# A change to a kernel

A Trainium2 kernel in raw Bass. Each change is traced through the code before it is run; then its result is given, and at the end why.

## The inputs

From the reference program:

~~~python
D_MODEL = 2048
BATCH = 1
SEQ = 256
DEPTH = 1
HEAD_DIM = 128
GRID_W = 64
Q_BLOCK = 128
EPS = 1e-6
A_HEADS = D_MODEL // (2 * HEAD_DIM)
A_KV_HEADS = A_HEADS // 4
A_GROUP = A_HEADS // A_KV_HEADS
A_ROPE_THETA = 10000.0
AXIAL_DIM = HEAD_DIM // 2
B_VDIM = 2 * HEAD_DIM
B_HEADS = D_MODEL // (2 * B_VDIM)
PARTIAL_ROPE_DIM = HEAD_DIM // 4
PARTIAL_ROPE_THETA = 500000.0
A_Q = A_HEADS * HEAD_DIM
A_KV = A_KV_HEADS * HEAD_DIM
B_QK = B_HEADS * 2 * HEAD_DIM
B_V = B_HEADS * B_VDIM
D_IN = A_Q + 2 * A_KV + 2 * B_QK + B_V
D_MIX = A_Q + B_V
D_FF = 5632
DEPTH_2 = 2
CTX_LEN = 256
POOL_WIDTH = D_MODEL // 4
CONV_WIDTH = D_MODEL // 4
NA_WIDTH = D_MODEL - POOL_WIDTH - CONV_WIDTH
MIX_WIDTH = POOL_WIDTH + NA_WIDTH + CONV_WIDTH
POOL_WINDOWS = (2, 4, 8, 16)
POOL_GROUP = POOL_WIDTH // len(POOL_WINDOWS)
NA_HEAD_DIM = 64
NA_HEADS = NA_WIDTH // NA_HEAD_DIM
NA_KH = 8
NA_KW = 16
ROPE_THETA = 10000.0
CONV_K = 31
NORM_EPS = 1e-6
LN_EPS = 1e-5
OFF_A_V = 0
def setup_inputs(seed=0):
    out = dict(first_inputs(seed))
    for name, value in second_inputs(seed + 1).items():
        if name != "x":
            out[name + "_2"] = value
    return out
def setup_inputs(seed=0):
    import zlib
    import numpy as np
    out = dict(_drawn_inputs(seed))
    spreads = {}
    factors = {'ffn1_norm': 5.081,
     'mix_norm': 3.025,
     'a_q_norm': 8.0,
     'a_k_norm': 8.0,
     'b_q_norm': 4.934,
     'b_k_norm': 4.578,
     'b_subln': 5.887,
     'ffn2_norm': 8.0,
     'out_norm': 2.875,
     'ctx_2': 2.794,
     'b_mod_2': 8.0,
     'norm_g_2': 8.0,
     'pool_scale_2': 4.243,
     'na_rpb_2': 24.703,
     'conv_dw_b_2': 57.762,
     'conv_ln_g_2': 42.021,
     'conv_ln_b_2': 64.0,
     'conv_pw_b_2': 60.247,
     'final_norm_g_2': 21.201}
    for name, (base, spread) in spreads.items():
        noise = np.random.default_rng([zlib.crc32(name.encode()), seed]).standard_normal(out[name].shape)
        drawn = base * np.exp(spread * noise) if base else spread * noise
        out[name] = __import__('jax').numpy.asarray(drawn.astype(out[name].dtype))
    for name, factor in factors.items():
        out[name] = (out[name] * factor).astype(out[name].dtype)
    return out
~~~

## The kernel

This version passes the check below. Parts that the changes do not touch are left out, as marked.

~~~python
from contextlib import ExitStack
import numpy as np
import concourse.bass as bass
from concourse import mybir
F32 = mybir.dt.float32
F32R = mybir.dt.float32r
ACT = mybir.ActivationFunctionType
ALU = mybir.AluOpType
AX = mybir.AxisListType.X
P = 128
D = 2048
KT = D // P
L = 256
CH = 512
# ... lines 15 to 17 left out
LN_EPS = 1e-5
HD = 128
# ... lines 20 to 22 left out
NA_H, NA_D = 16, 64
GRID = 64
# ... lines 25 to 29 left out
YW = L + TAPS
# ... lines 31 to 33 left out
RING = 4
# ... lines 35 to 38 left out
    rows, cols = np.floor(t / GRID).astype(np.float32), (t % GRID).astype(np.float32)
# ... lines 40 to 62 left out
FIRST_KEY = (0, 32, 96, 128)
def bias_rows(rpb):
# ... lines 65 to 69 left out
    first = np.clip(q_col - 8, 0, GRID - 16)
# ... lines 71 to 77 left out
        self.pieces, self.taken, self.groups, self.fulls, self.turns = pieces, taken, groups, fulls, turns
def build(nc, a, out, xs_dram):
    ctx = ExitStack()
    with ctx:
        sem_names = """raw0 raw1 raw2 raw3 hi_made lo_made pieces_used acc_done acc_taken tp_done tg_full tg_hi
            tg_lo ss_made var_made sd_made const_in rows_in cols_made cols_taken gate_act dve_step
             x_in0 x_in1 x_in2 x_in3 sq_made oh_hi oh_lo rope_in roped qk_ss qk_sd cg_done cg_taken s_done m_ready p_made pn_made
            o_done o_taken lam_e ob_made x4_in xs_out ctx_in c_raw c_again modg0 modg1 modd0 modd1 mod_done silu_c
            ca_const_in glu_made gates_made yt_done yt_taken pl_done pl_taken py_done py_taken pad_made
            conv_step cf_in cf_done z_made cz_done s_made pw_done yc_made na_in bias_in nil_made rot_made
            st_dve pt_done pt_taken gs_done gs_taken x4r_in fin_in y_out gate_diag rs_made cf_sd zt_done zt_taken w_made og_in s_diag sbc_done mods_made y1_made sig_made ag_made gc_made hq_made tq_done tq_taken
            vw_in cv_turned tmp_made y_made gr_made gt_done gt_taken""".split()
        S = {n: ctx.enter_context(nc.semaphore(n)) for n in sem_names}
        base = (nc.sbuf_base + 63) // 64 * 64
        top = [base]
        def at(name, offset, shape, dt=F32):
            top[0] = max(top[0], base + offset + 4 * int(np.prod(shape[1:])))
            return nc.alloc_sbuf_tensor_at(name, shape, dt, offset=base + offset)
        K1 = 1024
# ... lines 97 to 99 left out
        H = 32 * K1
        Q = 96 * K1
# ... lines 102 to 136 left out
        qkvg = at("qkvg", Q, [P, 4, 4, 2 * CH])
# ... lines 138 to 143 left out
        fgain = at("fgain", Q + 64 * K1, [P, D])
        yT = at("yT", Q + 64 * K1, [P, 4, 2, YW])
        cv = at("cv", Q + 73 * K1, [P, 4, 2 * L])
# ... lines 147 to 165 stand in the diff
        small = [Q + 106 * K1]
        def keep(name, shape, dt=F32):
            t = at(name, small[0], shape, dt)
            small[0] += (4 * int(np.prod(shape[1:])) + 31) // 32 * 32
            return t
        ident = keep("ident", [P, P])
# ... lines 172 to 175 left out
        dw = keep("dw", [P, 2, 128])
# ... lines 177 to 191 left out
        mx = keep("mx", [P, 2, 2])
# ... lines 193 to 196 left out
        bn = keep("bn", [P, 4, 6])
        mv = keep("mv", [P, 4, 2])
        sv = keep("sv", [P, 4])
# ... lines 200 to 204 left out
        acc = [ctx.enter_context(nc.psum_tensor(f"acc{i}", [P, CH], F32)) for i in range(4)]
        tp = [ctx.enter_context(nc.psum_tensor(f"tp{i}", [P, CH], F32)) for i in range(2)]
        cgw = ctx.enter_context(nc.psum_tensor("cgw", [P, 2, CH], F32))
        cg = [cgw[:, i, :] for i in range(2)]
        phases = {}
        total = [0, 0, 0, 0, 0]
        def phase(name, pieces, taken, groups, fulls=0, turns=None):
# ... lines 212 to 215 left out
        DK = FT
# ... lines 217 to 228 left out
        SEGS = [[(nm_, 2 * k, 2, 4) for k, nm_ in enumerate("qkvg")],
                [("q", 0, 2, 2), ("k", 2, 2, 4), ("v", 4, 2, 4), ("g", 6, 2, 2)]]
        NT = [4, 2]
        CA = ((10, 0), (11, 1), (0, 3), (1, 4), (12, 2))
        for ly in range(2):
# ... lines 234 to 245 left out
        TG = ((1, 0, 0, 0), (1, 1, 2, 1), (0, 0, 8, 0), (2, 0, 4, 1), (2, 1, 6, 0), (3, 0, 18, 1), (3, 1, 20, 0),
# ... lines 247 to 280 left out
        def kt_of(n):
            u, half = spot(n)
            return 2 * u + half
        def gate_at(nt, c, j):
            at_ = ((0, 8), (0, 9), (1, 3), (1, 4), (1, 7), (1, 8), (2, 3), (2, 4)) if nt == 4 else \
                ((0, 8), (1, 3), (2, 3), (3, 3))
            return [at_.index((c, j))] if (c, j) in at_ else []
        def strip_of(nt, i):
# ... lines 289 to 294 stand in the diff
            if b in (0, 3):
                return qkvg[:, 2, b // 3, cols]
            return vw1[:, cols] if b == 1 else vw2[cols.start // CH][:, cols.start % CH:cols.start % CH + cols.stop - cols.start]
        O_TURNED = (0, 1, 2, 3, 12, 13, 14, 15)
        def head_rows(nt, n):
            k = kt_of(n) - 4
            return qkvg[:, 3, 0:nt, k * P:(k + 1) * P]
# ... lines 302 to 318 left out
        def raw_piece(g):
            u, half = spot(g)
            return raw[:, u % RING, half * CH:(half + 1) * CH]
        def hi_piece(act, g):
            u, half = spot(g)
# ... lines 324 to 338 left out
        def chunk_pieces(pe, src, nt, p0, kts, bank, free, after=None, before=None, apart=False, between=None):
# ... lines 340 to 383 left out
        def bank_done(eng, ph, nt, c, t, kts=16):
# ... lines 385 to 421 left out
        def row_bc(ap, n):
            return bass.AP(tensor=ap.tensor, offset=ap.offset, ap=[[0, P], [1, n]])
# ... lines 424 to 437 left out
        def _(sp):
# ... lines 439 to 478 left out
            for ly in range(2):
# ... lines 480 to 487 left out
                for k, (c, _) in enumerate(CA):
                    if k == 2:
                        wait(sp, "acc_taken", phases[f"ca{ly}"].taken)
                        sp.dma_start(pmat[:], a["pmat"]).then_inc(S["ca_const_in"], 16)
                        sp.dma_start(wpool[:], a["w_pool_2"][ly].rearrange("g c d -> c g d")).then_inc(S["ca_const_in"], 16)
                        sp.dma_start(psc[:], row_bc(a["pool_scale_2"][ly], CH)).then_inc(S["ca_const_in"], 16)
                    if ly == 0 or k >= 2:
                        load_wide(win2[ly], ph, c, 1, k == 0, k)
                for nm_, c0, n_, _ in SEGS[ly]:
                    if nm_ == "k":
                        sp.wait_ge(S["tg_lo"], ph.groups)
                        sp.dma_start(ropn[:, 0], a["cosn"].rearrange("(t p) n -> p t n", p=P)).then_inc(S["na_in"], 16)
# ... lines 500 to 511 stand in the diff
                if ly == 0:
                    sp.dma_start(x4[:, 2:4, :], ctx_v).then_inc(S["x4r_in"], 16)
                load_wide(wout2[ly], phases[f"o2{ly}"], 0, 4, True)
            sp.wait_ge(S["y1_made"], 1)
            sp.dma_start(out_v[:, 1], x4[:, 1]).then_inc(S["y_out"], 16)
        @block.scalar
        def _(act):
            def consts():
                act.dma_start(ident[:], a["ident"]).then_inc(S["const_in"], 16)
                act.dma_start(vrow[:], a["vrows"]).then_inc(S["const_in"], 16)
            def row_consts():
                act.dma_start(brow[0:96, :], a["b_mod_2"].rearrange("l (k p) -> (l k) p", p=P)).then_inc(S["rows_in"], 16)
                for k, nm_ in enumerate(("conv_dw_b_2", "conv_ln_g_2", "conv_ln_b_2")):
                    act.dma_start(brow[96 + 8 * k:104 + 8 * k, :],
                                  a[nm_].rearrange("l (k p) -> (l k) p", p=P)).then_inc(S["rows_in"], 16)
# ... lines 527 to 593 left out
            def stream(p0, chunks, kts=16, last=False, after=None):
                for c in range(chunks):
                    for j in range(LOOK, kts + (0 if last and c == chunks - 1 else LOOK)):
                        hi_piece(act, p0 + kts * c + j)
                        if after:
                            after(c, j)
# ... lines 600 to 797 left out
            units = 0
            cgs = 12
            for ly in range(2):
                nt = NT[ly]
                z_side = (ca0_side, ca1_side)[ly]
                def ca_side(c, j, ly=ly, nt=nt, z_side=z_side):
# ... lines 804 to 820 left out
                    if (c, j) in pool_places(ly)[1]:
                        g = pool_places(ly)[1].index((c, j))
                        act.wait_ge(S["pl_done"], 4 * ly + g + 1)
                        act.activation(pdT[:, g, 0:nt * P], cg[g % 2][:, 0:nt * P], ACT.Copy).then_inc(S["pl_taken"], 1)
                for n in range(LOOK):
                    z_side(0, n)
                stream(phases[f"ca{ly}"].pieces, 5, after=ca_side)
                def gate_c(c, j, ly=ly, nt=nt):
# ... lines 829 to 860 stand in the diff
                    if kinds[u % U][1] < 2:
                        act.activation(pr[:, s, 0:NK], pr[:, s, 0:NK], ACT.Exp, bias=nm4[:, s, 0:1], scale=-1.0,
                                       accum_out=sm4[:, s, 0:1]).then_inc(S["p_made"], 1)
                    else:
                        for t in range(2):
                            cols = slice(t * L, (t + 1) * L)
                            ins = act.activation(pr[:, s, cols], pr[:, s, cols], ACT.Exp, bias=nm4[:, s, t:t + 1], scale=-1.0,
                                                 accum_out=sm4[:, s, t:t + 1])
                        ins.then_inc(S["p_made"], 1)
                def na_pt(u):
                    act.wait_ge(S["pt_done"], u0 + u + 1)
                    act.wait_ge(S["o_done"], 12 + v0 + max(u // 2 - 1, 0))
                    w = NK if kinds[u % U][1] < 2 else 2 * L
                    act.activation(pt[:, u % 4, 0:w], tp[u % 2][:, 0:w], ACT.Copy).then_inc(S["pt_taken"], 1)
                def step(g):
                    p = g // G
                    if g % G == (G - 2) and p < 7:
                        take_k(p + 1)
                    for u in (2 * g + 2, 2 * g + 3):
                        if g + 1 < 8 * G:
                            na_exp(u)
                    for u in (2 * g, 2 * g + 1):
# ... lines 883 to 889 stand in the diff
                na_pt(1)
                if G == 2:
                    take_k(1)
                na_groups(step, nt)
                units += 8 * U
                cgs += 16
# ... lines 896 to 943 left out
        def _(dve):
# ... lines 945 to 1065 left out
            def stream(ph, chunks, nt, evac, last=False, extra=None, after=None, first=0):
                for c in range(first, chunks):
                    for j in range(LOOK, 16 + (0 if last and c == chunks - 1 else LOOK)):
                        lo_piece(dve, ph.pieces + 16 * c + j)
                        if extra:
                            extra(c, j - LOOK)
                        if after:
                            after(c, j)
                    for t in range(nt):
                        bank_done(dve, ph, nt, c, t)
                        evac(c, t)
# ... lines 1077 to 1296 left out
                dve.tensor_tensor(xv, acc[2 * (c % 2) + t][:], xv, ALU.add).then_inc(S["acc_taken"], 1)
# ... lines 1298 to 1384 left out
                    dve.tensor_tensor(xv, tm3[:], xv, ALU.add).then_inc(S["acc_taken"], 1)
# ... lines 1386 to 1400 left out
            for ly in range(2):
# ... lines 1402 to 1405 left out
                    dve.tensor_copy(ca[:, CA[i][1], t], acc[first_bank(nt, i) + t][:]).then_inc(S["acc_taken"], 1)
# ... lines 1407 to 1429 left out
                ns_ = nt // 2
                def rope(c, j, ly=ly):
                    p, r = divmod(16 * c + j - LOOK, 4)
                    xv = qkvg[:, 0:2, 0:2, p * P:(p + 1) * P]
                    if r == 0:
                        dve.wait_ge(S["na_in"], 32 * (ly + 1))
                        wait(dve, "st_dve", 8 * ly + p)
                        dve.tensor_tensor(rot[:, 0], xv, ropn[:, 0].unsqueeze(1).broadcast_to([P, 2, 2, P]),
                                          ALU.mult).then_inc(S["rot_made"], 1)
                    elif r < 3:
# ... lines 1440 to 1443 left out
                            ins = dve.tensor_tensor(sh[:, i, :, :, hf, :], xh[:, i, :, :, 1 - hf, :], sn_h[:, :, :, hf, :],
                                                    ALU.mult)
                        ins.then_inc(S["rot_made"], 1)
# ... lines 1447 to 1490 stand in the diff
                        both = bass.AP(tensor=w.tensor, offset=w.offset, ap=[w.ap[0], [2 * NA_H * NB - first, 2], [1, NB]])
                        dve.tensor_tensor_reduce(pr[:, s, 0:NK].rearrange("p (s n) -> p s n", n=NB),
                                                 acc[e][:, 0:NK].rearrange("p (s n) -> p s n", n=NB), both, -1.0, 3e38,
                                                 ALU.add, ALU.min, nm4[:, s, 0:1]).then_inc(S["m_ready"], 1)
                    else:
                        for k in range(2):
                            cols = slice(k * L, (k + 1) * L)
                            ins = dve.tensor_tensor_reduce(pr[:, s, cols], acc[e][:, cols], nil, -1.0, 3e38, ALU.add, ALU.min,
                                                           nm4[:, s, k:k + 1])
                        ins.then_inc(S["m_ready"], 1)
# ... lines 1501 to 1506 stand in the diff
                    for k in range(n):
                        gv = qkvg[:, 3, t + k, g // G * P:(g // G + 1) * P].rearrange("p (e d) -> p e d", d=NA_D)
                        ins = dve.tensor_tensor(gv, gv, rr4[:, s:s + 2, k:k + 1].broadcast_to([P, 2, NA_D]), ALU.mult)
                    ins.then_inc(S["gr_made"], 1)
                def na_out(g):
                    t = kinds[2 * g % U][1]
                    n = 2 if t == 2 else 1
                    cols = slice(g % 2 * L, g % 2 * L + n * P)
                    block = qkvg[:, 3, t:t + n, g // G * P:(g // G + 1) * P]
                    dve.wait_ge(S["gt_done"], v0 + g + 1)
                    dve.tensor_copy(block, tok_tiles(acc[3][:, cols])).then_inc(S["gt_taken"], 1)
                    dve.wait_ge(S["o_done"], 12 + v0 + g + 1)
                    dve.wait_ge(S["gt_taken"], v0 + g + 1)
                    dve.tensor_tensor(block, tok_tiles(acc[2][:, cols]), block, ALU.mult).then_inc(S["o_taken"], 1)
                def step(g):
                    p = g // G
                    na_gate(g - 1)
                    if g % G == (G - 2) and p < 7:
                        take_q(p + 1)
                    for u in (2 * g + 2, 2 * g + 3):
# ... lines 1527 to 1560 stand in the diff
                    take_q(1)
                na_groups(step, nt)
                units += 8 * U
                def o_low(n, ly=ly, nt=nt):
                    dve.wait_ge(S["tg_hi"], phases[f"mx{ly}"].groups + n + 1)
                    high, low = (h[:, kt_of(n), 0:nt * P] for h in hT)
                    if n in O_TURNED:
                        dve.tensor_tensor(low, o_bank(nt, O_TURNED.index(n)), high.bitcast(F32),
                                          ALU.subtract).then_inc(S["tg_lo"], 1)
                    else:
                        dve.tensor_tensor(tok_tiles(low), head_rows(nt, n), tok_tiles(high.bitcast(F32)),
                                          ALU.subtract).then_inc(S["tg_lo"], 1)
                for n in range(LOOK):
                    o_low(n)
                def add_gated(i, t, ly=ly, nt=nt):
                    cols = bass.ds(i * CH, CH)
# ... lines 1577 to 1586 left out
                    dve.tensor_tensor(xv, tm2[:, t % 2], xv, ALU.add).then_inc(S["acc_taken"], 1)
# ... lines 1588 to 1635 left out
        def _(pe):
            def fill(bank, n):
                for _ in range(n):
                    pe.matmul(bank[:, 0:2 * P], ones[:], dw[:].rearrange("p a n -> p (a n)"), start=True, stop=True)
# ... lines 1640 to 1668 left out
            def gate_up(ph, nph, gates, turn):
# ... lines 1670 to 1679 left out
                for c in range(FC):
                    p0 = ph.pieces + 32 * c
                    for j in range(32):
                        kt, half = spot(j)
# ... lines 1684 to 1686 left out
                        for t in range(2):
# ... lines 1688 to 1695 left out
                            if kt == KT - 1:
                                pe.wait_ge(S["lo_made"], p0 + j + 1)
                                last = mm_low(pe, acc[2 * half + t][:], h1[0][:, kt, t * P:(t + 1) * P],
# ... lines 1699 to 1701 left out
                        if kt < KT - 1:
                            pe.wait_ge(S["lo_made"], p0 + j + 1)
                            for t in range(2):
                                last = mm_low(pe, acc[2 * half + t][:], h1[0][:, kt, t * P:(t + 1) * P],
# ... lines 1706 to 1712 left out
            def down_proj(ph, gates, u_turn, after, apart=False):
# ... lines 1714 to 1719 left out
                for c in range(4):
                    def free(t, c=c):
                        if c == 0:
                            pe.wait_ge(S["gate_act"], gates + 2 * FC)
                        else:
                            pe.wait_ge(S["acc_taken"], ph.taken + 2 * (c - 2) + t + 1)
# ... lines 1726 to 1741 stand in the diff
                        wait(pe, "acc_taken", ph.taken + 2 * (c - 2) + t + 1)
                    def used(h, kt, t, c=c):
                        if c == 0 and ready and (h, t) == (0, 0):
                            ready(kt)
                        return src(h, kt, t)
# ... lines 1747 to 1750 left out
            def hT_tile(h, kt, t):
# ... lines 1752 to 1755 left out
            pe.transpose(acc[0][:, 0:NV], vrow[:], ident[0:NV, 0:NV]).then_inc(S["cols_made"], 1)
# ... lines 1757 to 1781 left out
            def heads_turn(g):
                pos, half, _, bank = TG[g]
# ... lines 1784 to 1944 left out
            units, cgs = 0, 12
            for ly in range(2):
                nt = NT[ly]
                def ca_side(c, j, ly=ly, nt=nt):
                    if ly:
                        ca1_side(c, j)
                    if (c, j) == (2, 13) or (c, j) == (3, 3):
                        c0 = 0 if c == 2 else 2
# ... lines 1953 to 1973 left out
                    if c == 4 and j in ((4, 5, 10, 11) if ly == 0 else (9, 10)):
# ... lines 1975 to 1979 left out
                        for g in range(4):
                            ins = pe.matmul(cg[t % 2][:, g * P:(g + 1) * P], pdT[:, g, t * P:(t + 1) * P], wpool[:, g, :],
                                            start=True, stop=True)
# ... lines 1983 to 2030 stand in the diff
                        pe.wait_ge(S["cg_taken"], cgs + 2 * pair + 2)
                    pe.wait_ge(S["m_ready"], 16 + u0 + 2 * g)
                    q, kk = Tq[pair % 2], Tk[pair % 2]
                    for e, half in ((0, 0), (1, 1), (0, 1), (1, 0)) if t < 2 else ():
                        r, q0, k0 = slice(e * NA_D, (e + 1) * NA_D), t * P + half * 64, FIRST_KEY[2 * t + half]
                        pe.matmul(acc[e][half * 64:half * 64 + 64, 0:P], q[r, q0:q0 + 64], kk[r, k0:k0 + P], start=True,
# ... lines 2037 to 2048 left out
                def na_turn(u):
                    pe.wait_ge(S["p_made"], 16 + u0 + u + 1)
                    pe.wait_ge(S["pt_taken"], max(u0 + u - 1, 0))
                    for j in range(3 if kinds[u % U][1] < 2 else 4):
                        src = pr[:, u % 4, j * P:(j + 1) * P] if kinds[u % U][1] < 2 else \
# ... lines 2054 to 2056 left out
                def na_gate(g):
                    t, c0 = kinds[2 * g % U][1], g % 2 * L
# ... lines 2059 to 2064 left out
                def na_values(g):
                    t, c0 = kinds[2 * g % U][1], g % 2 * L
                    w, local = (P, 1) if t < 2 else (L, 0)
                    pe.wait_ge(S["pt_taken"], u0 + 2 * g + 2)
                    cols = [pair_cols(0, g // G, e * NA_D, NA_D) for e in range(2)]
# ... lines 2070 to 2074 left out
                    if g == 0 and local:
                        pe.wait_ge(S["vw_in"], 96 * (ly + 1))
# ... lines 2077 to 2082 left out
                def step(g):
                    p = g // G
                    if g % G == (G - 2) and p < 7:
                        staged(p + 1)
                    if g + 1 < 8 * G:
                        na_scores(g + 1)
                    for u in (2 * g, 2 * g + 1):
                        if g < 8 * G:
# ... lines 2091 to 2110 stand in the diff
                    staged(1)
                na_groups(step, nt)
                units += 8 * U
                cgs += 16
                pe.wait_ge(S["pt_taken"], units)
                ring = 8 // nt
                def o_turn(n, ly=ly, nt=nt, ring=ring):
# ... lines 2118 to 2122 left out
                    for t in range(nt):
                        src = ya[:, t, kt * P:(kt + 1) * P] if kt < 4 else gC[:, t, (kt - 12) * P:(kt - 11) * P]
# ... lines 2125 to 2161 left out
        def _(pool):
# ... lines 2163 to 2196 left out
            for ly in range(2):
# ... lines 2198 to 2202 left out
                if ly == 1:
                    pool.wait_ge(S["conv_step"], 132)
                    pool.wait_ge(S["tg_full"], phases["n41"].fulls + 16 + 6)
                pool.memset(yT[:, :, :, 0:PAD], 0.0).then_inc(S["pad_made"], 1)
# ... lines 2207 to 2219 stand in the diff
                        pool.dma_start(xs_v[:, :, c * CH:(c + 1) * CH], x4[:, 0:2, c * CH:(c + 1) * CH])\
                            .then_inc(S["xs_out"], 16)
            pool.wait_ge(S["tg_lo"], phases["o21"].groups)
            pool.dma_start(fgain[:], row_bc(a["final_norm_g_2"], D)).then_inc(S["fin_in"], 16)
def kinds_of(nt):
    return [(e, t) for t in ((0, 1, 2) if nt == 4 else (0, 1)) for e in range(2)]
def kernel(**inputs):
# ... lines 2227 to 2235 left out
    arrays.update(cosa=cosa, sina=sina, cosb=cosb, sinb=sinb, cosn=cosn, sinn=sinn, pmat=pool_matrices(),
                  ident=np.eye(P, dtype=np.float32))
# ... lines 2238 to 2245 left out
~~~

## The check

Each version is built for the chip and then run in the instruction-level simulator with its race detector on. The run must end, and the outputs must be finite and agree with the reference within bounds. A version can fail by a data race, a semaphore race, a deadlock, NaN or inf, wrong values, a read of memory that it has not written, or a refusal by the build. The simulator fills memory that was never written with NaN and refuses most reads of bytes that still belong to an earlier tile.

## Change 1, to the kernel above

~~~diff
--- before.py
+++ after.py
@@ -147,19 +147,19 @@
         ya = at("ya", Q + 83 * K1, [P, 4, CH])
         gC = at("gC", Q + 91 * K1, [P, 4, CH])
         dg = at("dg", Q + 83 * K1, [P, 2, CH])
-        Tq = [at("Tq0", H + 4 * K1, [P, CH]), at("Tq1", H, [P, CH])]
-        Tk = [at("Tk0", H + 6 * K1, [P, CH]), at("Tk1", H + 2 * K1, [P, CH])]
+        Tq = [at("Tq0", Q + 64 * K1, [P, CH]), at("Tq1", Q + 68 * K1, [P, CH])]
+        Tk = [at("Tk0", Q + 66 * K1, [P, CH]), at("Tk1", Q + 70 * K1, [P, CH])]
         rot = at("rot", Q + 99 * K1, [P, 2, 2, 2, P])
         vw1 = at("vw1", Q + 99 * K1, [P, 2 * CH])
         vw2 = [at("vw2a", Q + 103 * K1, [P, CH]), at("vw2b", Q + 81 * K1, [P, CH])]
         pr = at("pr", H + 8 * K1, [P, 4, CH])
         pt = at("pt", H + 31 * K1, [P, 4, CH])
         ropn = at("ropn", Q + 81 * K1, [P, 2, 2, P])
-        rn = at("rn", H + 18 * K1, [P, 2, 2, P])
-        zb = at("zb", H + 31 * K1, [P, 2, CH])
-        sT = at("sT", H + 35 * K1, [P, 2, CH])
-        cpw = at("cpw", H + 23 * K1, [P, 4, CH])
-        cpb = at("cpb", H + 21 * K1, [P, CH])
+        rn = at("rn", Q + 101 * K1, [P, 2, 2, P])
+        zb = qkvg[:, 3, :, CH:2 * CH]
+        sT = at("sT", Q + 64 * K1, [P, 4, CH])
+        cpw = at("cpw", Q + 73 * K1, [P, 4, CH])
+        cpb = at("cpb", Q + 99 * K1, [P, CH])
         ball = at("ball", H + 39 * K1, [P, NA_H * 6 * GRID + L])
         bias = ball[:, 0:NA_H * 6 * GRID].rearrange("p (h n) -> p h n", n=6 * GRID)
         nil = ball[:, NA_H * 6 * GRID:]
@@ -289,6 +289,16 @@
             return (i % 2, i // 2) if nt == 4 else (0, i)
         def o_bank(nt, k):
             return tp[k % 2][:] if nt == 4 else (tp[0], tp[1], acc[2], acc[3])[k % 4][:, 0:L]
+        def side_bank(ly, t):
+            return (cg[0], cg[1], tp[0], tp[1])[t] if ly == 0 else tp[t]
+        def taps_of(ly, p):
+            if p >= 64:
+                return (32 + p,) if p < 96 else ()
+            if ly == 0:
+                return range((3 * p + 1) // 2, (3 * p + 4) // 2)
+            return (p,) if p < 32 else (2 * p - 32, 2 * p - 31)
+        def piece_of(ly, first, t):
+            return first + (2 if ly else 1) * t
         def by_columns(c, nt):
             return yT[:, c].rearrange("p s n -> p (s n)")[:, 0:nt * P]
         def v_window(b, cols):
@@ -500,12 +510,6 @@
                         sp.dma_start(ropn[:, 1], a["sinn"].rearrange("(t p) n -> p t n", p=P)).then_inc(S["na_in"], 16)
                     load_wide(win2[ly], phases[f"s{ly}{nm_}"], c0 + 2, n_)
                 ahead(wout2[ly], phases[f"o2{ly}"], 0)
-                last = phases[f"mx{ly}"]
-                sp.wait_ge(S["pieces_used"], last.pieces)
-                sp.dma_start(cpw[:], a["conv_pw_2"][ly].rearrange("(k p) n -> p k n", p=P)).then_inc(S["cf_in"], 16)
-                sp.dma_start(cpb[:], row_bc(a["conv_pw_b_2"][ly:ly + 1, :], CH)).then_inc(S["cf_in"], 16)
-                for h in range(0, NA_H, 4):
-                    sp.dma_start(bias[:, h:h + 4, :], a["rpbx"][ly, :, h:h + 4, :]).then_inc(S["bias_in"], 16)
                 sp.wait_ge(S["o_taken"], o_total(ly + 1))
                 sp.wait_ge(S["xs_out"], XS_OUT[ly])
                 sp.dma_start(x4[:, 0:2, :], xs_v).then_inc(S["x4r_in"], 16)
@@ -829,32 +833,46 @@
                     if c == 0 and 5 <= j < 5 + nt:
                         act.wait_ge(S["acc_taken"], phases[f"ca{ly}"].taken + 5 * nt)
                         act.activation(gC[:, j - 5], ca[:, 2, j - 5], ACT.Silu).then_inc(S["gc_made"], 1)
-                for k, (nm_, _, n_, _) in enumerate(SEGS[ly]):
-                    stream(phases[f"s{ly}{nm_}"].pieces, n_, after=gate_c if k == 0 else None)
-                for c in range(4):
+                k0 = 4 if ly else 0
+                def turn_columns(c, ly=ly, nt=nt):
                     act.wait_ge(S["conv_step"], 132 * ly + 129 + c)
                     act.activation(by_columns(c, nt).rearrange("p (s n r) -> p s r n", r=4, n=GRID),
                                    cv[:, c, 0:nt * P].rearrange("p (s r n) -> p s r n", r=4, n=GRID),
                                    ACT.Copy).then_inc(S["cv_turned"], 1)
-                U = 6 if nt == 4 else 4
-                u0, v0, kinds = units, units // 2, kinds_of(nt)
-                act.wait_ge(S["acc_taken"], phases[f"mx{ly}"].taken)
-                act.activation(qkvg[:, 3, 0:nt], qkvg[:, 3, 0:nt], ACT.Silu).then_inc(S["gates_made"], 1)
-                act.wait_ge(S["z_made"], (5 if ly else 0) + 1)
-                act.activation(sv[:, 0:nt], sv[:, 0:nt], ACT.Sqrt).then_inc(S["cf_sd"], 1)
-                for t in range(nt):
-                    k = (4 if ly else 0) + t
-                    act.wait_ge(S["cz_done"], k + 1)
-                    if t >= 2:
-                        act.wait_ge(S["pw_done"], k - 1)
+                def conv_silu(t, ly=ly, k0=k0):
+                    act.wait_ge(S["cz_done"], k0 + t + 1)
                     for c in range(4):
-                        ins = act.activation(sT[:, t % 2, c * P:(c + 1) * P], cg[t % 2][:, c * P:(c + 1) * P], ACT.Silu,
+                        ins = act.activation(sT[:, t, c * P:(c + 1) * P], side_bank(ly, t)[:, c * P:(c + 1) * P], ACT.Silu,
                                              scale=cvec[:, 8 + 4 * ly + c:9 + 4 * ly + c],
                                              bias=cvec[:, 16 + 4 * ly + c:17 + 4 * ly + c])
                     ins.then_inc(S["s_made"], 1)
-                def take_k(p):
+                def gates(c, nt=nt, ly=ly):
+                    act.wait_ge(S["acc_taken"], phases[f"s{ly}g"].taken + nt * (c + 1))
+                    half = qkvg[:, 3, 0:nt, c * CH:(c + 1) * CH]
+                    act.activation(half, half, ACT.Silu).then_inc(S["gates_made"], 1)
+                def take_k(p, cgs=cgs):
                     act.wait_ge(S["cg_done"], cgs + 2 * p + 2)
                     act.activation(Tk[p % 2][:], cg[1][:], ACT.Copy).then_inc(S["cg_taken"], 1)
+                def g_side(c, j, ly=ly, nt=nt):
+                    p = 16 * c + j
+                    if p in (4, 5):
+                        turn_columns(2 * (p - 4))
+                        turn_columns(2 * (p - 4) + 1)
+                    if p == 15:
+                        act.wait_ge(S["z_made"], (5 if ly else 0) + 1)
+                        act.activation(sv[:, 0:nt], sv[:, 0:nt], ACT.Sqrt).then_inc(S["cf_sd"], 1)
+                    if p == 22:
+                        gates(0)
+                    for t in range(nt):
+                        if p == piece_of(ly, 24, t):
+                            conv_silu(t)
+                    if p == 33:
+                        take_k(0)
+                for k, (nm_, _, n_, _) in enumerate(SEGS[ly]):
+                    stream(phases[f"s{ly}{nm_}"].pieces, n_, after=gate_c if k == 0 else g_side if k == 3 else None)
+                U = 6 if nt == 4 else 4
+                u0, v0, kinds = units, units // 2, kinds_of(nt)
+                gates(1)
                 def na_exp(u):
                     s = u % 4
                     act.wait_ge(S["m_ready"], 16 + u0 + u + 1)
@@ -883,7 +901,6 @@
                         if g < 8 * G:
                             na_pt(u)
                 G = U // 2
-                take_k(0)
                 for u in range(4):
                     na_exp(u)
                 na_pt(0)
@@ -1447,44 +1464,79 @@
                     else:
                         dve.wait_ge(S["rot_made"], 3 * (8 * ly + p + 1))
                         dve.tensor_tensor(xv, rot[:, 0], rot[:, 1], ALU.add).then_inc(S["st_dve"], 1)
+                def stats(t, ly=ly):
+                    dve.wait_ge(S["cf_done"], (4 if ly else 0) + t + 1)
+                    link(dve.bn_stats(bn[:, t], side_bank(ly, t)[:]))
+                def variances(nt=nt):
+                    for t in range(nt):
+                        ins = dve.bn_aggr(mv[:, t], bn[:, t])
+                    link(ins)
+                    dve.tensor_scalar(sv[:, 0:nt], mv[:, 0:nt, 1], LN_EPS, None, ALU.add).then_inc(S["z_made"], 1)
+                def normed(t, ly=ly):
+                    dve.tensor_scalar(zb[:, t], side_bank(ly, t)[:], mv[:, t, 0:1], sv[:, t:t + 1], ALU.subtract,
+                                      ALU.mult).then_inc(S["z_made"], 1)
+                def conv_gate(t, ly=ly, nt=nt):
+                    if t == 0:
+                        dve.wait_ge(S["gc_made"], 4 * ly + nt)
+                        dve.wait_ge(S["cf_in"], 32 * (ly + 1))
+                    dve.wait_ge(S["pw_done"], (4 if ly else 0) + t + 1)
+                    if t:
+                        dve.wait_ge(S["yc_made"], (4 if ly else 0) + t)
+                    r2 = rn[:, 0].rearrange("p t n -> p (t n)"), rn[:, 1].rearrange("p t n -> p (t n)")
+                    for k in range(2):
+                        cols = slice(k * L, (k + 1) * L)
+                        ins = dve.tensor_tensor(r2[k], side_bank(ly, t)[:, cols], cpb[:, cols], ALU.add)
+                    link(ins)
+                    for k in range(2):
+                        cols = slice(k * L, (k + 1) * L)
+                        ins = dve.tensor_tensor(gC[:, t, cols], r2[k], gC[:, t, cols], ALU.mult)
+                    ins.then_inc(S["yc_made"], 1)
+                def take_q(p, cg0=12 + 16 * ly, nt=nt):
+                    dve.wait_ge(S["cg_done"], cg0 + 2 * p + 1)
+                    dve.tensor_scalar(Tq[p % 2][:, 0:nt * P], cg[0][:, 0:nt * P], NA_D ** -0.5, None,
+                                      ALU.mult).then_inc(S["cg_taken"], 1)
+                def conv_end(c, j, ly=ly, nt=nt):
+                    p = 16 * c + j
+                    for t in range(nt):
+                        if p == piece_of(ly, 9, t):
+                            stats(t)
+                        if p == piece_of(ly, 18, t):
+                            normed(t)
+                        if p == piece_of(ly, 28, t):
+                            conv_gate(t)
+                    if p == 13:
+                        variances()
+                    if p == 17:
+                        dve.wait_ge(S["cf_sd"], ly + 1)
+                        link(dve.reciprocal(sv[:, 0:nt], sv[:, 0:nt]))
+                    if p == 33:
+                        take_q(0)
                 for nm_, c0, n_, snt in SEGS[ly]:
                     def tap(i, s, c0=c0):
-                        j = i + c0
-                        dve.wait_ge(S["conv_step"], j * 16 + (132 * ly + s + 1))
-                        c, kk = s % 4, s // 4
-                        yv = yT[:, c, 0:ns_, bass.ds(j * 4 + kk, L)]
-                        av = cv[:, c, 0:nt * P].rearrange("p (s n) -> p s n", n=L)
-                        dve.scalar_tensor_tensor(out=av, in0=yv, scalar=dw[:, ly, bass.ds(j * 16 + s, 1)], in1=av,
-                                                 op0=ALU.mult, op1=ALU.add).then_inc(S["conv_step"], 1)
+                        for n in taps_of(ly, 16 * (i + c0) + s):
+                            dve.wait_ge(S["conv_step"], 132 * ly + n + 1)
+                            yv = yT[:, n % 4, 0:ns_, n // 4:n // 4 + L]
+                            av = cv[:, n % 4, 0:nt * P].rearrange("p (s n) -> p s n", n=L)
+                            dve.scalar_tensor_tensor(out=av, in0=yv, scalar=dw[:, ly, n:n + 1], in1=av,
+                                                     op0=ALU.mult, op1=ALU.add).then_inc(S["conv_step"], 1)
                     def take4(i, t, c0=c0, nm_=nm_, snt=snt):
                         bank = acc[first_bank(snt, i + (nm_ == "q")) + t]
                         dve.tensor_copy(qkvg[:, c0 // 2, t, bass.ds(i * CH, CH)], bank[:]).then_inc(S["acc_taken"], 1)
-                    stream(phases[f"s{ly}{nm_}"], n_, snt, take4, extra=tap, after=rope if nm_ == "v" else None)
-                for t in range(nt):
-                    dve.wait_ge(S["cf_done"], (4 if ly else 0) + t + 1)
-                    link(dve.bn_stats(bn[:, t], acc[t][:]))
-                for t in range(nt):
-                    ins = dve.bn_aggr(mv[:, t], bn[:, t])
-                link(ins)
-                dve.tensor_scalar(sv[:, 0:nt], mv[:, 0:nt, 1], LN_EPS, None, ALU.add).then_inc(S["z_made"], 1)
-                dve.wait_ge(S["cf_sd"], ly + 1)
-                link(dve.reciprocal(sv[:, 0:nt], sv[:, 0:nt]))
+                    stream(phases[f"s{ly}{nm_}"], n_, snt, take4, extra=tap,
+                           after=rope if nm_ == "v" else conv_end if nm_ == "g" else None)
                 U = 6 if nt == 4 else 4
                 u0, v0, kinds = units, units // 2, kinds_of(nt)
                 dve.wait_ge(S["acc_taken"], phases[f"mx{ly}"].taken)
                 cg0 = 12 + 16 * ly
                 G = U // 2
-                def take_q(p):
-                    dve.wait_ge(S["cg_done"], cg0 + 2 * p + 1)
-                    dve.tensor_scalar(Tq[p % 2][:, 0:nt * P], cg[0][:, 0:nt * P], NA_D ** -0.5, None,
-                                      ALU.mult).then_inc(S["cg_taken"], 1)
                 def na_max(u):
                     s = u % 4
                     e, t = kinds[u % U]
                     dve.wait_ge(S["s_done"], 16 + u0 + u + 1)
                     if u == 0:
-                        dve.wait_ge(S["bias_in"], 64 * (ly + 1))
                         dve.wait_ge(S["nil_made"], ly + 1)
+                    if u % (2 * U) == 0:
+                        dve.wait_ge(S["bias_in"], 64 * ly + 16 * (u // U // 2 + 1))
                     if t < 2:
                         first = (2 * (2 * (u // U) + e) + t) * NB
                         w = ball[:, first:first + NB]
@@ -1501,6 +1553,8 @@
                 def na_gate(g):
                     s, t = 2 * g % 4, kinds[2 * g % U][1]
                     n = 2 if t == 2 else 1
+                    if g == 0:
+                        dve.wait_ge(S["gates_made"], 2 * (ly + 1))
                     dve.wait_ge(S["p_made"], 16 + u0 + 2 * g + 2)
                     wait(dve, "gr_made", v0 + g - 1)
                     link(dve.reciprocal(rr4[:, s:s + 2, 0:n], sm4[:, s:s + 2, 0:n]))
@@ -1527,34 +1581,7 @@
                         if g + 1 < 8 * G:
                             na_max(u)
                     na_out(g - 1)
-                dve.wait_ge(S["gc_made"], 4 * ly + nt)
-                def conv_gate(t):
-                    if t == 0:
-                        dve.wait_ge(S["cf_in"], 32 * (ly + 1))
-                    dve.wait_ge(S["pw_done"], (4 if ly else 0) + t + 1)
-                    if t:
-                        dve.wait_ge(S["yc_made"], (4 if ly else 0) + t)
-                    r2 = rn[:, 0].rearrange("p t n -> p (t n)"), rn[:, 1].rearrange("p t n -> p (t n)")
-                    for k in range(2):
-                        cols = slice(k * L, (k + 1) * L)
-                        ins = dve.tensor_tensor(r2[k], tp[t % 2][:, cols], cpb[:, cols], ALU.add)
-                    link(ins)
-                    for k in range(2):
-                        cols = slice(k * L, (k + 1) * L)
-                        ins = dve.tensor_tensor(gC[:, t, cols], r2[k], gC[:, t, cols], ALU.mult)
-                    ins.then_inc(S["yc_made"], 1)
-                for t in range(nt):
-                    if t >= 2:
-                        dve.wait_ge(S["cz_done"], (4 if ly else 0) + t - 1)
-                    dve.tensor_scalar(zb[:, t % 2], acc[t][:], mv[:, t, 0:1], sv[:, t:t + 1], ALU.subtract,
-                                      ALU.mult).then_inc(S["z_made"], 1)
-                    if t >= 2:
-                        conv_gate(t - 2)
-                conv_gate(nt - 2)
-                take_q(0)
-                conv_gate(nt - 1)
                 dve.wait_ge(S["yc_made"], (4 if ly else 0) + nt)
-                dve.wait_ge(S["gates_made"], ly + 1)
                 for u in range(4):
                     na_max(u)
                 if G == 2:
@@ -1726,16 +1753,17 @@
                     chunk_pieces(pe, lambda h, kt, t: uT[h][:, kt, t * P:(t + 1) * P], 2, ph.pieces + DK * c, DK,
                                  acc[2 * (c % 2):2 * (c % 2) + 2], free, lambda j, c=c: beside(c, j),
                                  last_rows if c == 0 else None, apart and c == 3)
-            def pair_stream(ph, src, chunks, odd):
+            def pair_stream(ph, src, chunks, odd, after):
                 for c in range(chunks):
                     b = first_bank(2, c + odd)
                     chunk_pieces(pe, src, 2, ph.pieces + 16 * c, 16, acc[b:b + 2],
-                                 lambda t, c=c: pe.wait_ge(S["acc_taken"], ph.taken + 2 * (c - 2) + t + 1))
-            def stream(ph, src, chunks, nt, before):
+                                 lambda t, c=c: pe.wait_ge(S["acc_taken"], ph.taken + 2 * (c - 2) + t + 1),
+                                 lambda j, c=c: after(16 * c + j))
+            def stream(ph, src, chunks, nt, before, after=lambda p: None):
                 for c in range(chunks):
                     chunk_pieces(pe, src, nt, ph.pieces + 16 * c, 16, acc,
                                  lambda t, c=c: wait(pe, "acc_taken", ph.taken + nt * (c - 1) + t + 1 if c else
-                                                     ph.taken + min(t + 1 - before, 0)))
+                                                     ph.taken + min(t + 1 - before, 0)), lambda j, c=c: after(16 * c + j))
             def stream2(ph, src, chunks, after, ready=None):
                 for c in range(chunks):
                     def free(t, c=c):
@@ -1983,48 +2011,58 @@
                         ins.then_inc(S["py_done"], 1)
                 z_stream(phases[f"ca{ly}"], phases[f"n4{ly}"], nt, ca_side)
                 pe.wait_ge(S["tg_lo"], phases[f"ca{ly}"].groups)
-                before = nt
-                for nm_, _, n_, snt in SEGS[ly]:
-                    if snt == 2:
-                        pair_stream(phases[f"s{ly}{nm_}"], hT_tile, n_, int(nm_ == "q"))
-                    else:
-                        stream(phases[f"s{ly}{nm_}"], hT_tile, n_, snt, before=before)
-                    before = snt
                 pe.wait_ge(S["py_taken"], 4 * ly + nt)
-                fill(cg[0], 4)
-                pe.wait_ge(S["cv_turned"], 4 * (ly + 1))
                 pe.wait_ge(S["yt_taken"], 4 * (ly + 1))
-                for t in range(nt):
-                    pe.wait_ge(S["acc_taken"], phases[f"mx{ly}"].taken - 4 + t + 1)
+                def cv_turn(t, ly=ly, nt=nt):
+                    pe.wait_ge(S["cv_turned"], 4 * (ly + 1))
                     for c in range(4):
-                        ins = pe.transpose(acc[t][:, c * P:(c + 1) * P], by_columns(c, nt)[:, t * P:(t + 1) * P], ident[:])
+                        ins = pe.transpose(side_bank(ly, t)[:, c * P:(c + 1) * P], by_columns(c, nt)[:, t * P:(t + 1) * P],
+                                           ident[:])
                     ins.then_inc(S["cf_done"], 1)
-                def normed_turn(t):
+                def normed_turn(t, ly=ly):
                     pe.wait_ge(S["z_made"], (5 if ly else 0) + t + 2)
-                    if t >= 2:
-                        pe.wait_ge(S["s_made"], (4 if ly else 0) + t - 1)
                     for c in range(4):
-                        ins = pe.transpose(cg[t % 2][:, c * P:(c + 1) * P], zb[:, t % 2, c * P:(c + 1) * P], ident[:])
+                        ins = pe.transpose(side_bank(ly, t)[:, c * P:(c + 1) * P], zb[:, t, c * P:(c + 1) * P], ident[:])
                     ins.then_inc(S["cz_done"], 1)
-                def pointwise(t):
-                    k = (4 if ly else 0) + t
-                    pe.wait_ge(S["s_made"], k + 1)
-                    if t >= 2:
-                        pe.wait_ge(S["yc_made"], k - 1)
+                def pointwise(t, ly=ly):
+                    if t == 0:
+                        pe.wait_ge(S["cf_in"], 32 * (ly + 1))
+                    pe.wait_ge(S["s_made"], (4 if ly else 0) + t + 1)
                     for c in range(4):
-                        ins = pe.matmul(tp[t % 2][:], sT[:, t % 2, c * P:(c + 1) * P], cpw[:, c, :], start=(c == 0),
+                        ins = pe.matmul(side_bank(ly, t)[:], sT[:, t, c * P:(c + 1) * P], cpw[:, c, :], start=(c == 0),
                                         stop=(c == 3))
                     ins.then_inc(S["pw_done"], 1)
-                U = 6 if nt == 4 else 4
-                u0, v0, kinds = units, units // 2, kinds_of(nt)
-                G = U // 2
-                def staged(p):
+                def staged(p, ly=ly, nt=nt, cgs=cgs):
                     pe.wait_ge(S["st_dve"], 8 * ly + p + 1)
                     pe.wait_ge(S["cg_taken"], cgs + 2 * p)
                     for m in range(2):
                         for k in range(nt if m == 0 else 4):
                             ins = pe.transpose(cg[m][:, k * P:(k + 1) * P], qkvg[:, m, k, p * P:(p + 1) * P], ident[:])
                         ins.then_inc(S["cg_done"], 1)
+                def g_side(p, ly=ly, nt=nt):
+                    for t in range(nt):
+                        if p == 6 + t // 2:
+                            cv_turn(t)
+                        if p == piece_of(ly, 20, t):
+                            normed_turn(t)
+                        if p == piece_of(ly, 25, t):
+                            pointwise(t)
+                    if p == 30:
+                        if ly == 0:
+                            pe.wait_ge(S["yc_made"], 2)
+                        staged(0)
+                before = nt
+                for nm_, _, n_, snt in SEGS[ly]:
+                    side = g_side if nm_ == "g" else lambda p: None
+                    if snt == 2:
+                        pair_stream(phases[f"s{ly}{nm_}"], hT_tile, n_, int(nm_ == "q"), side)
+                    else:
+                        stream(phases[f"s{ly}{nm_}"], hT_tile, n_, snt, before, side)
+                    before = snt
+                U = 6 if nt == 4 else 4
+                u0, v0, kinds = units, units // 2, kinds_of(nt)
+                G = U // 2
+                pe.wait_ge(S["acc_taken"], phases[f"mx{ly}"].taken - 2)
                 def na_scores(g):
                     pair, t = g // G, kinds[2 * g % U][1]
                     if g % G == 0:
@@ -2091,20 +2129,10 @@
                             na_turn(u)
                     na_gate(g - 1)
                     na_values(g - 1)
-                fill(cg[0], 6)
-                normed_turn(0)
-                for t in range(nt):
-                    if t + 1 < nt:
-                        normed_turn(t + 1)
-                    if t == 0:
-                        pe.wait_ge(S["cf_in"], 32 * (ly + 1))
-                    if t == nt - 1:
-                        pe.wait_ge(S["s_made"], (4 if ly else 0) + nt)
-                        staged(0)
-                    pointwise(t)
                 na_scores(0)
                 na_scores(1)
                 pe.wait_ge(S["yc_made"], (4 if ly else 0) + nt)
+                pe.wait_ge(S["acc_taken"], phases[f"mx{ly}"].taken)
                 na_turn(0)
                 na_turn(1)
                 if G == 2:
@@ -2207,13 +2235,24 @@
                 pool.memset(yT[:, :, :, PAD + L:YW], 0.0).then_inc(S["pad_made"], 1)
                 pool.wait_ge(S["acc_taken"], phases[f"s{ly}g"].taken)
                 pool.wait_ge(S["st_dve"], 8 * (ly + 1))
-                pool.dma_start(vw1[0:96, :], qkvg[32:P, 2, 0, :]).then_inc(S["vw_in"], 16)
-                pool.dma_start(vw1[96:P, :], qkvg[0:32, 2, 1, :]).then_inc(S["vw_in"], 16)
+                pool.wait_ge(S["cv_turned"], 4 * (ly + 1))
+                pool.dma_start(cpw[:], a["conv_pw_2"][ly].rearrange("(k p) n -> p k n", p=P)).then_inc(S["cf_in"], 16)
+                pool.dma_start(cpb[:], row_bc(a["conv_pw_b_2"][ly:ly + 1, :], CH)).then_inc(S["cf_in"], 16)
                 for h in range(2):
                     pool.dma_start(vw2[h][0:32, :], qkvg[96:P, 2, 0, h * CH:(h + 1) * CH]).then_inc(S["vw_in"], 16)
                     pool.dma_start(vw2[h][32:P, :], qkvg[0:96, 2, 1, h * CH:(h + 1) * CH]).then_inc(S["vw_in"], 16)
-                pool.wait_ge(S["cf_in"], 32 * (ly + 1))
+                def bias_load(h, ly=ly):
+                    pool.dma_start(bias[:, h:h + 4, :], a["rpbx"][ly, :, h:h + 4, :]).then_inc(S["bias_in"], 16)
+                for h in (0, 4):
+                    pool.wait_ge(S["pieces_used"], phases[f"s{ly}g"].pieces + 24 + h)
+                    bias_load(h)
+                pool.wait_ge(S["yc_made"], (4 if ly else 0) + nt)
+                pool.dma_start(vw1[0:96, :], qkvg[32:P, 2, 0, :]).then_inc(S["vw_in"], 16)
+                pool.dma_start(vw1[96:P, :], qkvg[0:32, 2, 1, :]).then_inc(S["vw_in"], 16)
+                pool.wait_ge(S["pieces_used"], phases[f"mx{ly}"].pieces)
                 pool.memset(nil, 0.0).then_inc(S["nil_made"], 1)
+                for h in (8, 12):
+                    bias_load(h)
                 if ly == 0:
                     for c in range(4):
                         pool.wait_ge(S["acc_taken"], phases["o20"].taken + 4 * c + 2)
~~~

### Trace

1. Hunks in order.
- Buffers: Tq/Tk and sT (now 4 slots) move to Q+64K, rn to Q+101K, cpw to Q+73K, cpb to Q+99K; zb becomes `qkvg[:, 3, :, CH:2 * CH]`.
- Helpers: `side_bank`, `taps_of`, `piece_of`.
- SP: the cpw, cpb and four bias DMAs leave.
- ACT: column turns, Sqrt, conv Silu, halved gates and `take_k(0)` go inside the g stream.
- DVE: stats, normed, conv_gate and `take_q(0)` go inside it too; the taps are re-paced; `bias_in` is waited for in steps of 16; `gates_made` moves into na_gate.
- PE: stream callbacks; cv_turn, normed_turn, pointwise and staged(0) inside g; both `fill` calls go; acc_taken waits are split.
- Pool: issues cpw, cpb, vw2, bias 0 and 4, vw1, nil, bias 8 and 12.

2. Do the taps still cover 0..127 once each? ly 0: p=0 gives range(0,2), p=1 gives {2}, p=2 gives {3,4}, p=63 gives {95}. ly 1: p=31 gives {31}, p=32 gives {32,33}, p=63 gives {94,95}. From p=64, 32+p runs 96..127, ending with v. The last window is 31:287 for TAPS of at least 31; TAPS itself is not printed. ACT's wait for 132*ly+129+c stays the count after tap 124+c, so `turn_columns(c)` overwrites yT[:, c] only after its last reader.

3. Does Q+64K..72K hold three lives safely? yT columns are read by `cv_turn` (PE p=6,7). sT is written after `cz_done`, which PE increments at p=20 or later, in program order after every cv_turn. Tq0 and Tk0 lie on sT[0] and sT[1]; `take_q(0)` and `take_k(0)` wait for cg_done from `staged(0)` at p=30, after the last pointwise (p=28 in ly 0, 27 in ly 1). The page on TensorE has matmuls complete in program order, so these lives do not overlap.

4. cpw over cv, 8 KiB each: the pool waits for `cv_turned` 4*(ly+1), the last reads of cv. cpb and rn over rot: the pool has waited for st_dve 8*(ly+1), and rn is written by DVE after its wait for `pw_done`, which follows DVE's own `z_made`, made after its rope. vw1 (99K..103K) covers both and is issued only after `yc_made` reaches base+nt. Nothing escapes here.

5. zb is the second half of g. Chunk 0's `take4` writes columns 0:512 and `gates(0)` touches only those. Chunk 1's `take4` waits for the bank after piece 31, when PE is past every normed_turn. The bytes are free in between.

6. Can the in-stream waits lock? The printed p==33 needs a LOOK of at least 2; LOOK's own line is left out. ly 0 with LOOK 2: ACT turns columns at 4,5; PE cv_turn at 6,7; DVE stats at 9..12, variances at 13; ACT Sqrt at 15; DVE reciprocal at 17, normed at 18..21; PE normed_turn at 20..23; ACT Silu at 24..27; PE pointwise at 25..28; DVE conv_gate at 28..31; PE staged at 30 waits for yc_made 2, made at DVE p=29; take_q and take_k come at 33. Each wait points to an earlier piece. ly 1 gives 9/11, 18/20, 20/22, 24/26, 25/27, 28/30, also forward. No cycle shows.

7. PSUM: ly 0 uses cg[0], cg[1], tp[0], tp[1], one bank per t, and the chain cf_done, z_made, cz_done, s_made, pw_done, yc_made hands each bank between engines. `staged(0)` reuses cg after yc_made 2. `na_turn` uses tp after yc_made nt. `na_scores` takes acc[0] and acc[1] after mx.taken-2: in ly 0 evacuations run t=0..3, and in ly 1 the last two belong to the last chunk's pair. Banks hand over cleanly.

8. Is ball written under live hT? The hT layout lines are left out; if the low half starts at H+32K with 2 KiB per kt, heads 0..3 (H+39K..45K) are kt 3..6, gated by 24 pieces used, and heads 4..7 (45K..51K) are kt 6..9, gated by 28. Heads 8..15 and nil follow `mx` pieces. With kt in stream order this closes; the printed lines show no conflict.

9. How is each bias load awaited? All four run `.then_inc(S["bias_in"], 16)` on one semaphore. Before, the single wait was for 64*(ly+1), the full sum. Now at u=0 DVE waits for 64*ly+16, at u=2U for +32, then +48, +64. Between `bias_load(0)` and `bias_load(4)` the pool waits for pieces_used +28, which PE raises; nothing makes the pool wait for load 0's completion. Loads 8 and 12 follow after yc_made and mx pieces, again with no bias_in wait.

10. Could something else hold load 4 back until DVE has passed its wait for 16? Load 4 needs only 28 pieces, while na_max(0) comes after all 32 are evacuated. So load 4 is normally issued before DVE reaches that wait, and `nil_made` orders only a memset. With loads 0 and 4 both in flight the count 16 can be made of, for example, 10 increments of load 0 and 6 of load 4. The Trainium skill (DMA: Bandwidth & Descriptors) says this exactly: two DMAs in flight on one semaphore let the wait for 16·(k+1) pass early, engines finish independently, and one queue does not order completion. The waits for +32 and +48 have the same hole; only +64 is sound.

11. Of the other shared DMA semaphores, cf_in is awaited at 32*(ly+1), vw_in at 96*(ly+1), na_in at 32*(ly+1), all full sums. Their order changed, not their meaning. `gates_made` 2*(ly+1) matches two increments per layer.

12. Weighing: buffer lives, banks and waits of the moved convolution close on printed lines. The stepped `bias_in` wait in na_max does not: a wait for 16 can be met by increments of different unordered DMAs. It exists on every schedule where load 4 is out before the wait, which is the ordinary one, already in ly 0. Reading an unlanded bias row would be its consequence. The forecast is a semaphore race on `bias_in`; the residual chance of a pass rests on a detector treating DMAs of one pool queue as ordered.

Verdict before the run: it fails with a semaphore race (chance of passing: 20 in 100).

### Result

The version failed with a semaphore race.

~~~text
SemaphoreRace: DVE (I-13683) waits for semaphore $173 bias_in >= 16, which can be met by Pool (I-35516) (incremented it to 16) and also by Pool (I-35525) (incremented it to 64): on hardware the wait may pass after either.
~~~

## Trying a fix

Steps 9 and 10 found it: `na_max`'s first stepped wait is DVE I-13683. The Pool increments to 16 and 64, likely loads 0 and 12 in layer 0, are two of its unordered `bias_in` increments. Each load needs its own semaphore; a full-sum wait would discard the stepping.

~~~diff
--- before.py
+++ after.py
@@ -85,5 +85,5 @@
             o_done o_taken lam_e ob_made x4_in xs_out ctx_in c_raw c_again modg0 modg1 modd0 modd1 mod_done silu_c
             ca_const_in glu_made gates_made yt_done yt_taken pl_done pl_taken py_done py_taken pad_made
-            conv_step cf_in cf_done z_made cz_done s_made pw_done yc_made na_in bias_in nil_made rot_made
+            conv_step cf_in cf_done z_made cz_done s_made pw_done yc_made na_in bias_in0 bias_in4 bias_in8 bias_in12 nil_made rot_made
             st_dve pt_done pt_taken gs_done gs_taken x4r_in fin_in y_out gate_diag rs_made cf_sd zt_done zt_taken w_made og_in s_diag sbc_done mods_made y1_made sig_made ag_made gc_made hq_made tq_done tq_taken
             vw_in cv_turned tmp_made y_made gr_made gt_done gt_taken""".split()
@@ -1537,5 +1537,5 @@
                         dve.wait_ge(S["nil_made"], ly + 1)
                     if u % (2 * U) == 0:
-                        dve.wait_ge(S["bias_in"], 64 * ly + 16 * (u // U // 2 + 1))
+                        dve.wait_ge(S[f"bias_in{4 * (u // U // 2)}"], 16 * (ly + 1))
                     if t < 2:
                         first = (2 * (2 * (u // U) + e) + t) * NB
@@ -2243,5 +2243,5 @@
                     pool.dma_start(vw2[h][32:P, :], qkvg[0:96, 2, 1, h * CH:(h + 1) * CH]).then_inc(S["vw_in"], 16)
                 def bias_load(h, ly=ly):
-                    pool.dma_start(bias[:, h:h + 4, :], a["rpbx"][ly, :, h:h + 4, :]).then_inc(S["bias_in"], 16)
+                    pool.dma_start(bias[:, h:h + 4, :], a["rpbx"][ly, :, h:h + 4, :]).then_inc(S[f"bias_in{h}"], 16)
                 for h in (0, 4):
                     pool.wait_ge(S["pieces_used"], phases[f"s{ly}g"].pieces + 24 + h)
~~~

Each semaphore now receives one load per layer, and `16 * (ly + 1)` is its full sum. Layer 1's loads follow `st_dve` counts that DVE raises after layer 0's `na_max` waits, so they cannot meet those waits. Three more semaphores join 108 names, likely within the 256 on the core, of which some are reserved. The remaining risk is a fault the race hid: a left-out use of `bias_in`, or a conflict between `ball` and unprinted hT readers. Chance of passing: 77 in 100.

The patched version passed the check.

The pass confirms that a separate semaphore per load removes the race, in the simulator; the patched version was not run on a chip. The patch cures the fault: each stepped wait now counts one load per layer, and the early loads and staged waits of the change remain. It costs three more semaphores. "Each load needs its own semaphore" was too strict: a pool wait for each earlier load's full count before the next load would also have kept the stepping sound, at the price of holding the later loads back. The printed waits on `cf_in`, `vw_in` and `na_in` are for full sums, so these three need no such mend; the waits on some other shared counts, such as `ca_const_in`, are left out and not judged here.

## Why change 1 failed

On a semaphore raised by DMAs alone, an increment that a `>=` wait did not count is safe only when it is ordered after the wait or after the increments that the wait counted. The message shows that rule broken. Before the change one wait for `64 * (ly + 1)` counted all four loads, so no increment of that layer was left over. A chip could read a stale bias, since the Trainium skill's DMA page reports stale reads when two DMAs in flight share a count.

The trace in hindsight. Steps 9 and 10 decided it: four loads, one semaphore, partial counts.

Step 10 is false in "`nil_made` orders only a memset" and too weak in "normally issued": at `u == 0` DVE waits for `nil_made` before `bias_in`, and the pool issues loads 0 and 4 ahead of that memset, so both are always issued first. For loads 0 and 4 only completion is unordered.

Step 1 is false in placing both halved gates inside the g stream: `gates(0)` is inside it, and `gates(1)` follows it. Step 11's "Their order changed" holds for `cf_in` and `vw_in` only; the change does not touch the loads on `na_in`.

The trace paired loads 0 and 4 in its example; the message pairs load 0 with load 12, which step 9 noted runs without a `bias_in` wait.

Step 6 rests on an assumed LOOK, step 8 on an unprinted hT layout. The patched version's pass, with those lines unchanged, settles both only for the simulator.

To carry over. When one wait for the sum of several DMAs on a semaphore is split into partial counts, check that each later DMA is issued only after the earlier wait has passed or the earlier DMAs have completed; otherwise give the loads that each wait counts a semaphore of their own.
